# A change to a kernel

A Trainium2 kernel in raw Bass. Each change is traced through the code before it is run; then its result is given, and at the end why.

## The inputs

From the reference program:

~~~python
D_MODEL = 1024
BATCH = 1
SEQ = 256
DEPTH = 1
GRID_W = 64
CTX_LEN = 256
N_MIXERS = 2
N_A_LAYERS = (DEPTH + N_MIXERS - 1) // N_MIXERS
N_B_LAYERS = DEPTH // N_MIXERS
EPS = 1e-6
HG_EXPAND = 128
HG_HEADS = D_MODEL // HG_EXPAND
HG_DK = HG_EXPAND
HG_DV = D_MODEL // HG_HEADS
HG_F = HG_HEADS * HG_DK
CHUNK = 64
D_RNN = D_MODEL
LRU_BLOCKS = 4
LRU_BW = D_RNN // LRU_BLOCKS
LRU_CONV_W = 4
LRU_C = 8.0
D_FF = 2816
FFN_CONV_W = 3
RET_HEADS = 4
RET_DK = 128
RET_DV = 256
RET_CHUNK = 128
SWA_HEADS = 8
SWA_KV_HEADS = 2
SWA_DH = 64
WINDOW = 128
D_FF_2 = 4 * D_MODEL
RET_QK = RET_HEADS * RET_DK
RET_V = RET_HEADS * RET_DV
SWA_Q = SWA_HEADS * SWA_DH
SWA_KV = SWA_KV_HEADS * SWA_DH
IN_SPLITS = (RET_QK, RET_QK, RET_V, RET_V, SWA_Q, SWA_KV, SWA_KV, D_MODEL, D_MODEL)
D_IN = sum(IN_SPLITS)
SPLIT_IDX = tuple(int(i) for i in np.cumsum(IN_SPLITS)[:-1])
_drawn_inputs = setup_inputs
def setup_inputs(seed=0):
    out = dict(first_inputs(seed))
    for name, value in second_inputs(seed + 1).items():
        if name != "x":
            out[name + "_2"] = value
    return out
def setup_inputs(seed=0):
    import zlib
    import numpy as np
    out = dict(_drawn_inputs(seed))
    spreads = {}
    factors = {'hg_lb_logits': 8.0,
     'hg_gnorm': 2.758,
     'ffn_conv_b': 2.94,
     'sinks_2': 3.299,
     'post_mix_norm_2': 3.718,
     'pre_mlp_norm_2': 12.264,
     'post_mlp_norm_2': 15.99}
    for name, (base, spread) in spreads.items():
        noise = np.random.default_rng([zlib.crc32(name.encode()), seed]).standard_normal(out[name].shape)
        drawn = base * np.exp(spread * noise) if base else spread * noise
        out[name] = __import__('jax').numpy.asarray(drawn.astype(out[name].dtype))
    for name, factor in factors.items():
        out[name] = (out[name] * factor).astype(out[name].dtype)
    return out
~~~

## The kernel

This version passes the check below. Parts that the changes do not touch are left out, as marked.

~~~python
from contextlib import ExitStack
import numpy as np
import concourse.bass as bass
from concourse import mybir
F32 = mybir.dt.float32
F32R = mybir.dt.float32r
I32 = mybir.dt.int32
ACT = mybir.ActivationFunctionType
ALU = mybir.AluOpType
AX = mybir.AxisListType.X
P = 128
D = 1024
KT = D // P
T = 256
TC = 2 * T
EPS = 1e-6
RING = 4
# ... lines 18 to 23 stand in the diff
NCH = T // CH
D_FF = 2816
JF = D_FF // P
R_HEADS = 4
R_DV = 256
S_HEADS = 8
S_DH = 64
D_FF2 = 4096
JM = D_FF2 // P
# ... lines 33 to 41 left out
N_MLP = N_MOUT + KT
N_ALL = N_MLP + 2 * JM
T_QS, T_KS, T_VS, T_QR, T_KR, T_VR, T_GR, T_GS, T_GT = 0, 4, 5, 6, 10, 14, 22, 30, 38
# ... lines 45 to 51 left out
N_PAR = _at
CON = {"ident": 0, "ones": P, "scan": 2 * P, "decay": 2 * P + 2 * TC, "dist": 2 * P + 2 * TC + 3 * P * R_HEADS}
N_CON = CON["dist"] + 3 * P
ARENA = 14080
FAR = 1e30
def constants():
# ... lines 58 to 67 left out
    for h in range(R_HEADS):
        lg = np.log(np.float32(1.0) - np.exp2(np.float32(-5.0 - h)))
        d0 = np.where(i >= j, np.exp(lg * np.maximum(i - j, 0)), 0.0)
        at = CON["decay"] + 3 * P * h
# ... lines 72 to 76 left out
    prev = np.where(k > q, q + P - k, FAR)
# ... lines 78 to 85 left out
HIGH_BANKS = (4, 5, 6, 7)
# ... lines 87 to 95 left out
class Chunk:
    def __init__(self, base, m=0, i=0, per=0):
        assert per % RING == 0
        self.n = i * per + (base + m)
        self.slot = (base + m) % RING
        self.round = i * (per // RING) + (base + m) // RING
        self.least = base + m
def build(nc, tok_in, cc_in, ada_in, stream_in, par_in, con_in, msk_in, sink_in, out):
    ctx = ExitStack()
    with ctx:
# ... lines 106 to 108 left out
        def S(name):
            if name not in sems:
                sems[name] = ctx.enter_context(nc.semaphore(name))
            return sems[name]
        raw = [sb(f"raw{i}", D) for i in range(RING)]
        w_hi = [sb(f"w_hi{i}", D, F32R) for i in range(RING)]
        w_lo = [sb(f"w_lo{i}", D, F32R) for i in range(RING)]
        con = sb("con", N_CON)
        msk = sb("msk", 4 * CH, I32)
        par = sb("par", N_PAR)
        sink = sb("sink", S_HEADS)
        cc = sb("cc", 2 * KT)
        xres = sb("xres", KT * T)
        tok = sb("tok", KT * TC)
        wide = sb("wide", KT * TC)
        h_hi = sb("h_hi", KT * TC, F32R)
        h_lo = sb("h_lo", KT * TC, F32R)
# ... lines 126 to 129 left out
        psum = [ctx.enter_context(nc.psum_tensor(f"bank{i}", [P, 512], F32)) for i in range(8)]
        ident = con[:, 0:P]
        ones = con[:, P:2 * P]
        scan_mask = [con[:, CON["scan"] + d * TC:CON["scan"] + (d + 1) * TC] for d in range(2)]
        dist = con[:, CON["dist"]:CON["dist"] + 3 * P]
        used = [0]
        def part(cols):
            used[0] += cols
            assert used[0] <= ARENA
            return arena[:, used[0] - cols:used[0]]
        def p1(name, k=0, n=1):
            return par[:, bass.ds(k + PAR[name], n)]
# ... lines 142 to 146 left out
        cs = tiny(2 * KT)
# ... lines 148 to 150 left out
        lb_m = tiny(16)
        lb_d = tiny(32)
        mod = tiny(ADA)
        mod_c = tiny(ADA_FIRST)
        gain_l = tiny(KT)
        gain_c = tiny(KT)
        gain_2 = tiny(KT)
        sink_neg = tiny(S_HEADS)
        s_max = [tiny(2) for _ in range(2)]
        s_neg = [tiny(2) for _ in range(2)]
        s_sum = [tiny(2) for _ in range(2)]
        s_sink = [tiny(2) for _ in range(2)]
        s_den = [tiny(2) for _ in range(2)]
        v_mean = tiny(8)
        rstd = part(TC)
# ... lines 166 to 175 stand in the diff
        sc_T = part(8 * CH)
        v_cur = part(4 * P)
        o_sq = part(T)
# ... lines 179 to 184 stand in the diff
        u_f = [part(T) for _ in range(2)]
        m_relu = [part(T) for _ in range(2)]
        used[0] = TC
        s_q = part(4 * T)
        s_k = part(T)
        s_v = part(T)
        r_q = part(4 * T)
        r_k = part(4 * T)
        r_v = part(8 * T)
        gate_r = part(8 * T)
# ... lines 195 to 210 left out
        def gate_dst(t):
            dst, k = (silu_g, t - T_GR) if t < T_GS else (gate_s, t - T_GS) if t < T_GT else (gate_r, t - T_GT)
# ... lines 213 to 215 left out
        e_qe = wide[:, 512:1024]
        e_ke = wide[:, 1024:1536]
        e_qd = wide[:, 1536:2048]
        e_kd = wide[:, 2048:3072]
        v_T = [wide[:, 3072:3584], wide[:, 3584:4096]]
        def kv_at(d, s):
            c = s - 1 if d == 0 else NCH - s
            col = 0 if s == 0 else {(0, 1): 1, (0, 3): 2, (1, 2): 3, (0, 2): 1, (1, 1): 2, (1, 3): 3}[d, s]
            return psum[6 + (d if s == 0 else c % 2)][:, col * P:(col + 1) * P]
        v_all = tok
# ... lines 226 to 232 stand in the diff
        def lo(dve, c):
            if c.least >= N_ALL:
                return
            dve.wait_ge(S("split_hi"), c.n + 1)
            dve.tensor_tensor(w_lo[c.slot][:, :], raw[c.slot][:, :], w_hi[c.slot][:, :].bitcast(F32),
                              ALU.subtract).then_inc(S("split_lo"), 1)
        def three(pe, dst, w, cols, a_hi, a_lo, start, stop):
            hi_w, lo_w = w_hi[w][:, cols], w_lo[w][:, cols]
            pe.matmul(dst, hi_w, a_hi, start=start, stop=False, skip_group_check=True)
            pe.matmul(dst, hi_w, a_lo, start=False, stop=False, skip_group_check=True)
            return pe.matmul(dst, lo_w, a_hi, start=False, stop=stop, skip_group_check=True)
        def column_tile(pe, c, dst, width, n_tok, input_tiles=None, halfway=None):
            pe.wait_ge(S("split_lo"), c.n + 1)
            for k in range(KT):
                if input_tiles is not None:
                    pe.wait_ge(S("h_lo"), input_tiles + k + 1)
                last = three(pe, dst, c.slot, slice(k * P, k * P + P), h_hi[:, k * width:k * width + n_tok],
# ... lines 250 to 252 left out
            last.then_inc(S("multiplied"), 1)
        def row_tile(pe, c, banks, a_hi, a_lo, first, stop):
            pe.wait_ge(S("split_lo"), c.n + 1)
            for m in range(KT):
                last = three(pe, psum[banks[m // 2]][:, (m % 2) * T:(m % 2) * T + T], c.slot,
# ... lines 258 to 261 left out
        def by_tile(x, n=KT):
            return x.rearrange("p (k t) -> p k t", k=n)
        def over_tiles(x, n=KT):
            return x.rearrange("p (o t) -> p o t", o=1).broadcast_to([P, n, x.shape[1]])
        def norm_sum(pe, k, bank=7):
            for m in range(KT):
                pe.wait_ge(S("norm_squares"), k * KT + m + 1)
                last = pe.matmul(psum[bank][:, 0:T], ones, wide[:, m * T:m * T + T], start=m == 0, stop=m == KT - 1)
            last.then_inc(S("norm_summed"), 1)
        def norm_mean(dve, k, bank=7):
# ... lines 272 to 292 left out
        def split_h_hi(act, q, shift=None):
            for m in range(KT):
                act.wait_ge(S("h_full"), (q - 1) * KT + m + 1)
                x, dst = normed[:, m * T:m * T + T], h_hi[:, m * T:m * T + T]
# ... lines 297 to 300 left out
        def norm_input(dve, k, q, gain, shift=None):
            dve.wait_ge(S("norm_rstd"), k + 1)
            behind = 2
            for m in range(KT + behind):
# ... lines 305 to 307 left out
                if m >= behind:
                    t = m - behind
                    x, dst = normed[:, t * T:t * T + T], h_lo[:, t * T:t * T + T]
                    high = h_hi[:, t * T:t * T + T].bitcast(F32)
                    dve.wait_ge(S("h_hi"), q * KT + t + 1)
                    if shift is None:
                        dve.tensor_tensor(dst, x, high, ALU.subtract).then_inc(S("h_lo"), 1)
                    else:
                        dve.scalar_tensor_tensor(dst, x, shift(t), high, ALU.add, ALU.subtract).then_inc(S("h_lo"), 1)
        def add_product(dve, gain, n_done, banks):
            dve.wait_ge(S("multiplied"), n_done)
            for m in range(KT):
                x = xres[:, m * T:m * T + T]
                dve.scalar_tensor_tensor(x, psum[banks[m // 2]][:, (m % 2) * T:(m % 2) * T + T], gain(m), x,
                                         ALU.mult, ALU.add).then_inc(S("residual"), 1)
        def add_normed_product(dve, k, gain, count, banks):
            dve.wait_ge(S("norm_rstd"), k + 1)
            for m in range(KT + 1):
                if m < KT:
                    dve.scalar_tensor_tensor(normed[:, m * T:m * T + T], psum[banks[m // 2]][:, (m % 2) * T:(m % 2) * T + T],
                                             gain(m), rstd[:, 0:T], ALU.mult, ALU.mult).then_inc(S("product_normed"), 1)
                if m >= 1:
                    dve.wait_ge(S("product_normed"), count * KT + m)
                    x = xres[:, (m - 1) * T:m * T]
                    dve.tensor_tensor(x, x, normed[:, (m - 1) * T:m * T], ALU.add).then_inc(S("residual"), 1)
        block = ctx.enter_context(nc.Block())
        @block.sync
        def _(sp):
            def load(src, row, slot):
# ... lines 337 to 353 stand in the diff
                sp.dma_start(out[:, x], xres[:, x]).then_inc(S("stored"), 16)
# ... lines 355 to 389 stand in the diff
                if h >= 1:
                    act.wait_ge(S("multiplied"), h)
# ... lines 392 to 397 stand in the diff
                log_exp_tables(act)
                act.wait_ge(S("f"), h * 2 + 2)
                act.activation(f_buf, f_buf, ACT.Ln).then_inc(S("log_f"), 1)
            def exps(h, old):
                act.wait_ge(S("scanned"), h * 2 + 2)
                if old:
                    act.wait_ge(S("k_d"), h)
# ... lines 405 to 407 left out
                for d in range(2):
                    total = d * TC + (TC - 1 if d == 0 else T)
                    act.activation(e_kd[:, d * TC + T:(d + 1) * TC], b_buf[:, d * TC + T:(d + 1) * TC], ACT.Exp,
                                   scale=-1.0, bias=b_buf[:, total:total + 1]).then_inc(S("e_kc"), 1)
                act.wait_ge(S("d1"), h * 2 + 2)
                act.activation(e_qe, d1, ACT.Exp).then_inc(S("e_qe"), 1)
                act.activation(e_ke, d1, ACT.Exp, scale=-1.0).then_inc(S("e_ke"), 1)
                act.wait_ge(S("d3"), h * 2 + 2)
                x = e_kd.rearrange("p (d t) -> p d t", d=2)[:, :, 0:T]
                act.activation(x, x, ACT.Exp).then_inc(S("e_kd"), 1)
            def out_squares(h):
                act.wait_ge(S("o"), h + 1)
                act.activation(o_sq, psum[5][:, T:2 * T], ACT.Square).then_inc(S("o_squares"), 1)
# ... lines 421 to 590 left out
            def mlp_tile(t, p, s, n_done, has_old):
# ... lines 592 to 596 left out
                act.activation(y_hi[:, s * T:s * T + T], u_f[p], ACT.Copy).then_inc(S("m_hi"), 1)
# ... lines 598 to 603 left out
            with act.Fori(0, (JM - MLP_PEEL) // 4 - 1) as i:
                for u in range(4):
# ... lines 606 to 608 left out
                    hi(act, Chunk(mlp_first(MLP_PEEL), 2 * u + 1 + AHEAD, i, 8))
            for j in range(JM - 4, JM):
                hi(act, Chunk(mlp_first(j), AHEAD))
                mlp_tile(j - 1, (j - 1) % 2, (j - 1) % 4, mlp_first(j - 1) + 1, True)
                hi(act, Chunk(mlp_first(j), 1 + AHEAD))
            mlp_tile(JM - 1, (JM - 1) % 2, (JM - 1) % 4, mlp_first(JM - 1) + 1, True)
            square_banks(act, N_ALL, LOW_BANKS)
# ... lines 616 to 639 stand in the diff
                        pe.wait_ge(S("v_T"), h - 1)
                    column_tile(pe, Chunk(N_V, h), psum[h % 2][:, :], TC, TC, input_tiles=0 if h == 0 else None)
                if h >= 1:
                    pe.wait_ge(S("v_T"), h)
                    if h >= 3:
                        pe.wait_ge(S("v"), h - 2)
                    for b in range(4):
# ... lines 647 to 652 stand in the diff
            def turn(p, part_, bank):
# ... lines 654 to 660 stand in the diff
                    behind, ahead = (HALF, 0) if d == 0 else (0, HALF)
                    for c in range(NCH):
# ... lines 663 to 672 stand in the diff
                pe.wait_ge(S("k_dT"), h * 2 + 2)
                pe.wait_ge(S("v_cur"), h + 1)
                for d in range(2):
# ... lines 676 to 679 left out
                    for s in range(1, NCH):
                        c = s - 1 if d == 0 else NCH - s
                        rows = slice(CH * (c % 2), CH * (c % 2) + CH)
                        x = (2 * d + c // 2) * P
                        last = pe.matmul(kv_at(d, s), k_dT[rows, x:x + P], v_cur[rows, (c // 2) * P:(c // 2 + 1) * P],
                                         start=True, stop=True, skip_group_check=True)
                last.then_inc(S("kv"), 1)
            def outputs(h, p):
                pe.wait_ge(S("masked"), h * 2 + 2)
                pe.wait_ge(S("state"), h * 8 + 8)
                for c in range(NCH):
                    dst = psum[5][:, T + c * CH:T + (c + 1) * CH]
                    for d in range(2):
# ... lines 693 to 696 left out
                        last = pe.matmul(dst, state[:, (4 * d + pos) * P:(4 * d + pos + 1) * P],
# ... lines 698 to 744 left out
            pe.wait_ge(S("k_d"), HEADS)
# ... lines 746 to 750 left out
            turn(1, 1, 3)
            out_row(4)
            key_values(HEADS - 1)
# ... lines 754 to 759 stand in the diff
            def ffn_up(j, p, c, has_old, first=False):
# ... lines 761 to 766 stand in the diff
                row_tile(pe, c, LOW_BANKS, y_hi[:, s * T:s * T + T], y_lo[:, s * T:s * T + T], first, last)
            for j in range(FFN_PEEL):
                c = ffn_first(j)
# ... lines 770 to 772 left out
            with pe.Fori(0, (JF - FFN_PEEL) // 4) as i:
# ... lines 774 to 782 left out
            def turn_values(t):
# ... lines 784 to 787 left out
                for b in range(2):
                    last = pe.transpose(psum[4 + v % 2][:, b * P:b * P + P], v_tmp[v % 2][:, b * P:b * P + P], ident)
                last.then_inc(S("v2_turned"), 1)
            def swa_scores(e):
                g, x = e // 4, (e % 4) * T
                rows = slice(S_DH * g, S_DH * g + S_DH)
# ... lines 794 to 797 left out
                dst = psum[5 + e % 2]
                pe.matmul(dst[:, 0:P], s_q[rows, x:x + P], s_k[rows, 0:P], start=True, stop=True, skip_group_check=True)
                pe.matmul(dst[:, P:3 * P], s_q[rows, x + P:x + T], s_k[rows, 0:T], start=True, stop=True,
                          skip_group_check=True).then_inc(S("s_scores"), 1)
            def turn_probs(e):
# ... lines 803 to 805 left out
                for b in range(3):
                    last = pe.transpose(psum[7][:, b * P:b * P + P], s_p[e % 2][:, b * P:b * P + P], ident)
# ... lines 808 to 819 left out
            def ret_scores(r):
                dst = psum[5 + r % 2]
# ... lines 822 to 900 left out
            with pe.Fori(0, (JM - MLP_PEEL) // 4) as i:
# ... lines 902 to 904 left out
                    mlp_down(i * 4 + (j - 2), (j - 2) % 4, Chunk(mlp_first(MLP_PEEL), 2 * u + 1, i, 8), False, False)
            for t in range(JM - 2, JM):
                mlp_down(t, t % 4, Chunk(N_ALL - JM + t), False, t == JM - 1)
# ... lines 908 to 921 stand in the diff
            dve.wait_ge(S("lb_exp"), 1)
            dve.tensor_tensor(lb_m, lb_d[:, 0:16], lb_d[:, 16:32], ALU.add).then_inc(S("lb_sum"), 1)
            dve.wait_ge(S("lb_sum"), 1)
            dve.reciprocal(lb_m, lb_m).then_inc(S("lb_r"), 1)
            dve.wait_ge(S("lb_r"), 1)
            dve.tensor_tensor(lb, lb_d[:, 0:16], lb_m, ALU.mult).then_inc(S("lb"), 1)
# ... lines 928 to 971 stand in the diff
                return x.rearrange("p (c t) -> p c t", c=NCH)
            def distances(h):
                dve.wait_ge(S("scanned"), h * 2 + 2)
                for d in range(2):
                    b = chunks(b_buf[:, d * TC:d * TC + T])
                    at = CH // 2 if d == 0 else CH - 1 - CH // 2
                    dve.tensor_tensor(chunks(d1[:, d * T:(d + 1) * T]), b, b[:, :, at:at + 1].broadcast_to([P, NCH, CH]),
                                      ALU.subtract).then_inc(S("d1"), 1)
                for d in range(2):
                    b = chunks(b_buf[:, d * TC:d * TC + T])
                    at = CH - 1 if d == 0 else 0
                    dve.tensor_tensor(chunks(e_kd[:, d * TC:d * TC + T]), b[:, :, at:at + 1].broadcast_to([P, NCH, CH]), b,
                                      ALU.subtract).then_inc(S("d3"), 1)
# ... lines 985 to 987 left out
            def scale_qk(h, p):
                dve.wait_ge(S("qg"), h + 1)
                q = over_tiles(qg[p][:, 0:T], 2)
# ... lines 991 to 1002 stand in the diff
            def out_gated(h, p):
                dve.wait_ge(S("o_rstd"), h + 1)
                dve.tensor_tensor(o_n, psum[5][:, T:2 * T], o_rs, ALU.mult).then_inc(S("o_n"), 1)
                dve.wait_ge(S("o_n"), h + 1)
                dve.scalar_tensor_tensor(y_f, o_n, p1("gnorm"), qg[p][:, T:2 * T], ALU.mult, ALU.mult).then_inc(S("y_full"), 1)
            def out_lo(h):
                dve.wait_ge(S("y_hi"), h + 1)
                dve.tensor_tensor(y_lo[:, bass.ds(h * T, T)], y_f, y_hi[:, bass.ds(h * T, T)].bitcast(F32),
                                  ALU.subtract).then_inc(S("y_lo"), 1)
            def forget(h):
                for d in range(2):
                    dve.wait_ge(S("f_sigmoid"), h * 2 + (d + 1))
                    x = f_buf[:, d * TC:(d + 1) * TC]
                    dve.tensor_scalar(x, x, lb_om[:, bass.ds(h + d * HEADS, 1)], lb[:, bass.ds(h + d * HEADS, 1)],
                                      ALU.mult, ALU.add).then_inc(S("f"), 1)
            def values_and_mask(h, old):
# ... lines 1019 to 1021 left out
                dve.tensor_copy(v_cur, v_all[:, bass.ds(h * 512, 512)]).then_inc(S("v_cur"), 1)
                for odd in range(2):
                    rows = slice(CH * odd, CH * odd + CH)
                    dst = sc_T.rearrange("p (n q t) -> p n q t", q=2, t=CH)[rows, :, odd, :]
                    dve.copy_predicated(dst, by_tile(msk[rows, :], 4), by_tile(psum[5][rows, 0:T], 4)).then_inc(S("masked"), 1)
            def states(h):
                dve.wait_ge(S("kv"), h + 1)
                for s in range(NCH):
                    for d in range(2):
                        dst = state[:, (4 * d + s) * P:(4 * d + s + 1) * P]
# ... lines 1032 to 1040 left out
            def scan(h):
                dve.wait_ge(S("log_f"), h + 1)
                dve.tensor_tensor_scan(b_buf[:, 0:TC], scan_mask[0], f_buf[:, 0:TC], 0.0, ALU.mult, ALU.add).then_inc(S("scanned"), 1)
                dve.tensor_tensor_scan(b_buf[:, TC:2 * TC][:, ::-1], scan_mask[1], f_buf[:, TC:2 * TC][:, ::-1], 0.0,
                                       ALU.mult, ALU.add).then_inc(S("scanned"), 1)
            def head(h, u, at, prev, prev2):
# ... lines 1047 to 1054 left out
                lo(dve, at(1 + AHEAD))
# ... lines 1056 to 1058 left out
                if prev:
                    values_and_mask(h - 1, prev2)
                if prev2:
                    out_lo(h - 2)
                lo(dve, at(2 + AHEAD))
# ... lines 1064 to 1071 stand in the diff
                for u in range(2):
                    head(i * 2 + (2 + u), u, lambda m: Chunk(N_HEAD + 8, 4 * u + m, i, 8), True, True)
            silu_qg(HEADS - 1, 1)
            scan(HEADS - 1)
            distances(HEADS - 1)
            lo(dve, Chunk(N_HOUT, 2))
            scale_qk(HEADS - 1, 1)
            lo(dve, Chunk(N_HOUT, 3))
            lo(dve, Chunk(N_HOUT, 4))
# ... lines 1081 to 1084 left out
            lo(dve, Chunk(N_HOUT, 6))
            out_lo(HEADS - 2)
            lo(dve, Chunk(N_HOUT, 7))
            states(HEADS - 1)
            lo(dve, Chunk(N_FFN))
            lo(dve, Chunk(N_FFN, 1))
            out_mean(HEADS - 1, psum[3][:, 0:T])
# ... lines 1092 to 1097 stand in the diff
            def ffn_tile(t, p, s):
                for half in range(2):
                    z = psum[4 + 2 * half + p]
                    x = conv[p][half]
                    dve.wait_ge(S("conv_mid"), t * 2 + (1 + half))
                    dve.scalar_tensor_tensor(x[:, 1:T], z[:, 0:T - 1], p1("conv_w", t + half * JF), x[:, 1:T],
                                             ALU.mult, ALU.add).then_inc(S("conv_left"), 1)
                for half in range(2):
# ... lines 1106 to 1108 left out
                    dve.scalar_tensor_tensor(x[:, 0:T - 1], z[:, 1:T], p1("conv_w", t + (4 * JF + half * JF)), x[:, 0:T - 1],
                                             ALU.mult, ALU.add).then_inc(S("conv"), 1)
# ... lines 1111 to 1114 left out
                dve.tensor_tensor(y_lo[:, s * T:s * T + T], u_f[p], y_hi[:, s * T:s * T + T].bitcast(F32),
                                  ALU.subtract).then_inc(S("u_lo"), 1)
# ... lines 1117 to 1289 left out
def _columns(w):
    n = w.shape[1]
    return w.reshape(KT, P, n // P, P).transpose(2, 1, 0, 3).reshape(n // P, P, D)
def _rows(w):
    return w.reshape(-1, P, D)
def _vec(v):
    return v.reshape(-1, P).T
def _tiles(x):
    return x.T.reshape(KT, P, -1).transpose(1, 0, 2)
def kernel(**inputs):
    import concourse.bacc as bacc
    from concourse.bass_utils import run_bass_kernel_spmd as run
    a = {k: np.asarray(v) for k, v in inputs.items()}
# ... lines 1303 to 1309 stand in the diff
    down = _rows(a["ffn_w_down"][0])
    ffn = []
    for j in range(JF + 2):
# ... lines 1313 to 1315 left out
    edges = np.cumsum([0, 512, 512, 1024, 1024, 512, 128, 128, D, D])
    r_q, r_k, r_v, r_g, s_q, s_k, s_v, g_r, g_s = (w2[:, i:j] for i, j in zip(edges[:-1], edges[1:]))
    s_q = s_q.reshape(D, 2, 4, S_DH).transpose(0, 2, 1, 3).reshape(D, 512)
# ... lines 1319 to 1327 left out
    par = np.concatenate([_vec(v) for v in (
# ... lines 1329 to 1331 left out
    con, msk = constants()
# ... lines 1333 to 1341 left out
~~~

## The check

Each version is built for the chip and then run in the instruction-level simulator with its race detector on. The run must end, and the outputs must be finite and agree with the reference within bounds. A version can fail by a data race, a semaphore race, a deadlock, NaN or inf, wrong values, a read of memory that it has not written, or a refusal by the build. The simulator fills memory that was never written with NaN and refuses most reads of bytes that still belong to an earlier tile.

## Change 1, to the kernel above

~~~diff
--- before.py
+++ after.py
@@ -18,6 +18,7 @@
 AHEAD = 2
 ADA = 6 * KT
 ADA_FIRST = 2 * KT
+GROUPS = 3
 HEADS = 8
 CH = 64
 HALF = CH // 2
@@ -166,10 +167,10 @@
         f_buf = part(2 * TC)
         b_buf = part(2 * TC)
         k_buf = part(2 * TC)
-        q_e = [part(2 * T) for _ in range(2)]
+        q_e = part(2 * T)
         q_d = [part(2 * T) for _ in range(2)]
-        k_e = [part(2 * T) for _ in range(2)]
-        k_d = [part(2 * TC) for _ in range(2)]
+        k_e = part(2 * T)
+        k_d = part(2 * TC)
         qg = [part(2 * T) for _ in range(2)]
         k_dT = part(8 * P)
         state = part(8 * P)
@@ -179,6 +180,14 @@
         o_rs = part(T)
         o_n = part(T)
         y_f = part(T)
+        gate2_sum = part(D)
+        gate2_raw = part(D)
+        used[0] = TC
+        mod_sum = [part(D) for _ in range(GROUPS)]
+        mod_raw = [part(D) for _ in range(2 * GROUPS)]
+        assert used[0] <= 9728
+        mod_rows = mod_raw[0]
+        mod_rows2 = mod_raw[1]
         used[0] = TC
         conv = [[part(T) for _ in range(2)] for _ in range(2)]
         f_silu = [part(T) for _ in range(2)]
@@ -226,7 +235,7 @@
         def hi(act, c):
             if c.least >= N_ALL:
                 return
-            act.wait_ge(S(f"loaded{c.slot}"), c.round * 16 + 16 * (ADA // RING + 1))
+            act.wait_ge(S(f"loaded{c.slot}"), c.round * 16 + 16 * (ADA_FIRST // RING + 1))
             if c.least >= RING:
                 act.wait_ge(S("multiplied"), c.n - (RING - 1))
             act.activation(w_hi[c.slot][:, :], raw[c.slot][:, :], ACT.Copy).then_inc(S("split_hi"), 1)
@@ -337,17 +346,39 @@
                 sp.dma_start(raw[slot][:, :], src[bass.ds(row, P), :]).then_inc(S(f"loaded{slot}"), 16)
             for a in range(RING):
                 load(ada_in, a * P, a)
-            with sp.Fori(1, ADA // RING) as i:
+            with sp.Fori(1, ADA_FIRST // RING) as i:
                 for u in range(RING):
                     sp.wait_ge(S("ada_done"), i * RING + (u + 1 - RING))
                     load(ada_in, i * (RING * P) + u * P, u)
             for n in range(RING):
-                sp.wait_ge(S("ada_done"), ADA - RING + 1 + n)
+                sp.wait_ge(S("ada_done"), ADA_FIRST - RING + 1 + n)
                 load(stream_in, n * P, n)
-            with sp.Fori(1, N_ALL // RING) as i:
+            for h in range(HEADS):
+                for g in range(GROUPS):
+                    n = GROUPS * h + g
+                    slot = n % (2 * GROUPS)
+                    if h >= 2:
+                        sp.wait_ge(S("mod_summed"), n - 2 * GROUPS + 1)
+                    elif slot < 2:
+                        sp.wait_ge(S("mod_turned"), 2)
+                    sp.dma_start(mod_raw[slot], ada_in[(ADA_FIRST + n) * P:(ADA_FIRST + n + 1) * P, :]).then_inc(
+                        S(f"mod_loaded{slot}"), 16)
+                sp.wait_ge(S("split_lo"), h + 1)
+                load(stream_in, (RING + h) * P, (RING + h) % RING)
+            gate2_row = (ADA_FIRST + GROUPS * KT) * P
+            def load_stream(i):
                 for u in range(RING):
                     sp.wait_ge(S("split_lo"), i * RING + (u + 1 - RING))
                     load(stream_in, i * (RING * P) + u * P, u)
+            i_head = (RING + HEADS) // RING
+            sp.dma_start(gate2_raw, ada_in[gate2_row:gate2_row + P, :]).then_inc(S("gate2_in"), 16)
+            load_stream(i_head)
+            with sp.Fori(1, HEADS) as h:
+                sp.wait_ge(S("gate2_summed"), h)
+                sp.dma_start(gate2_raw, ada_in[bass.ds(h * P + gate2_row, P), :]).then_inc(S("gate2_in"), 16)
+                load_stream(h + i_head)
+            with sp.Fori(i_head + HEADS, N_ALL // RING) as i:
+                load_stream(i)
             for half in range(2):
                 x = slice(half * 4 * T, half * 4 * T + 4 * T)
                 sp.wait_ge(S("residual"), 4 * KT + 4 * half + 4)
@@ -355,35 +386,42 @@
             sp.wait_ge(S("stored"), 32)
         @block.scalar
         def _(act):
-            act.dma_start(cc[:, :], cc_in).then_inc(S("small_in"), 16)
-            act.dma_start(par[:, :], par_in).then_inc(S("small_in"), 16)
-            act.dma_start(con[:, :], con_in).then_inc(S("con_in"), 16)
-            act.dma_start(tok[:, :], tok_in).then_inc(S("tok_in"), 16)
-            act.dma_start(by_tile(xres[:, :]), by_tile(tok_in)[:, :, 0:T]).then_inc(S("xres_in"), 16)
-            act.dma_start(msk[:, :], msk_in).then_inc(S("late_in"), 16)
-            act.dma_start(sink[:, :], sink_in.partition_broadcast(P)).then_inc(S("late_in"), 16)
+            act.dma_start(cc[:, :], cc_in).then_inc(S("cc_in"), 16)
+            act.dma_start(con[:, 0:2 * P], con_in[:, 0:2 * P]).then_inc(S("con_in"), 16)
+            for b in range(4):
+                x = slice(b * 2 * TC, (b + 1) * 2 * TC)
+                act.dma_start(tok[:, x], tok_in[:, x]).then_inc(S(f"tok_in{b}"), 16)
+            act.dma_start(par[:, :], par_in).then_inc(S("par_in"), 16)
             log_exp_tables(act)
-            act.wait_ge(S("small_in"), 32)
+            act.wait_ge(S("cc_in"), 16)
             act.activation(cs_e, cc[:, :], ACT.Exp, scale=-1.0).then_inc(S("cs_exp"), 1)
+            for b in range(4):
+                x = slice(b * 2 * TC, (b + 1) * 2 * TC)
+                act.wait_ge(S(f"tok_in{b}"), 16)
+                act.activation(wide[:, x], tok[:, x], ACT.Square).then_inc(S("tok_squares"), 1)
             act.wait_ge(S("lb_diff"), 1)
             act.activation(lb_d, lb_d, ACT.Exp).then_inc(S("lb_exp"), 1)
-            act.wait_ge(S("tok_in"), 16)
-            act.activation(wide[:, :], tok[:, :], ACT.Square).then_inc(S("tok_squares"), 1)
             act.wait_ge(S("tok_mean"), 1)
             act.activation(rstd, rstd, ACT.Ln).then_inc(S("tok_log"), 1)
             act.wait_ge(S("tok_log"), 1)
             act.activation(rstd, rstd, ACT.Exp, scale=-0.5).then_inc(S("tok_rstd"), 1)
-            act.wait_ge(S("gains"), 1)
+            for a, rows in enumerate((mod_rows, mod_rows2)):
+                act.wait_ge(S("ada_done"), (a + 1) * KT)
+                for b in range(2):
+                    act.activation(rows[0:2, b * 512:b * 512 + 512], psum[4 + 2 * a + b][0:2, :],
+                                   ACT.Copy).then_inc(S("mod_rows"), 1)
+            act.wait_ge(S("mod_first"), 1)
+            act.wait_ge(S("tok_normed"), 1)
             for k in range(KT):
-                x = tok[:, k * TC + T:(k + 1) * TC]
-                last = act.activation(x, x, ACT.Identity, scale=gain_c[:, k:k + 1], bias=mod_c[:, k:k + 1])
-            last.then_inc(S("ctx_modulated"), 1)
-            act.wait_ge(S("lat_modulated"), 1)
-            act.wait_ge(S("ctx_modulated"), 1)
-            for k in range(KT):
-                act.activation(h_hi[:, k * TC:(k + 1) * TC], tok[:, k * TC:(k + 1) * TC], ACT.Copy).then_inc(S("h_hi"), 1)
-            for n in range(AHEAD):
-                hi(act, Chunk(n))
+                for at, gain, shift in ((k * TC, gain_l, mod), (k * TC + T, gain_c, mod_c)):
+                    last = act.activation(h_hi[:, at:at + T], tok[:, at:at + T], ACT.Identity, scale=gain[:, k:k + 1],
+                                          bias=shift[:, k:k + 1])
+                last.then_inc(S("h_hi"), 1)
+                if k < AHEAD:
+                    hi(act, Chunk(k))
+            act.dma_start(con[:, 2 * P:N_CON], con_in[:, 2 * P:N_CON]).then_inc(S("con_late_in"), 16)
+            act.dma_start(msk[:, :], msk_in).then_inc(S("late_in"), 16)
+            act.dma_start(sink[:, :], sink_in.partition_broadcast(P)).then_inc(S("late_in"), 16)
             for h in range(HEADS + 1):
                 if h < HEADS:
                     hi(act, Chunk(N_V, h + AHEAD))
@@ -392,6 +430,7 @@
                     if h >= 3:
                         act.wait_ge(S("v_turned"), h - 2)
                     act.activation(v_T[(h - 1) % 2], psum[(h - 1) % 2][:, :], ACT.Copy).then_inc(S("v_T"), 1)
+            act.dma_start(by_tile(xres[:, :]), by_tile(tok_in)[:, :, 0:T]).then_inc(S("xres_in"), 16)
             def silu_parts(h, n_done):
                 act.wait_ge(S("multiplied"), n_done)
                 act.activation(qg_s, psum[2][:, :], ACT.Sigmoid).then_inc(S("qg_sigmoid"), 1)
@@ -616,24 +655,31 @@
             norm_rstd(act, 5)
         @block.tensor
         def _(pe):
+            pe.wait_ge(S("cs"), 1)
             pe.wait_ge(S("con_in"), 16)
-            pe.wait_ge(S("tok_squares"), 1)
-            for k in range(KT):
-                last = pe.matmul(psum[1][:, :], ones, wide[:, k * TC:(k + 1) * TC], start=k == 0, stop=k == KT - 1)
-            last.then_inc(S("tok_summed"), 1)
-            pe.wait_ge(S("cs"), 1)
-            def ada(bank, col, slot, rounds):
+            def ada(k, group, slot, rounds, first, last):
                 pe.wait_ge(S(f"loaded{slot}"), rounds * 16 + 16)
-                for k in range(KT):
-                    last = pe.matmul(psum[bank][:, bass.ds(col, 2)], raw[slot][:, k * P:k * P + P],
-                                     cs[:, 2 * k:2 * k + 2], start=k == 0, stop=k == KT - 1, skip_group_check=True)
-                last.then_inc(S("ada_done"), 1)
-            with pe.Fori(0, ADA_FIRST // RING) as i:
-                for u in range(RING):
-                    ada(0, i * (2 * RING) + 2 * u, u, i)
-            with pe.Fori(ADA_FIRST // RING, ADA // RING) as i:
-                for u in range(RING):
-                    ada(2, i * (2 * RING) + (2 * u - 2 * ADA_FIRST), u, i)
+                for b in range(2):
+                    done = pe.matmul(psum[4 + 2 * group + b][0:2, :], cs[:, 2 * k:2 * k + 2], raw[slot][:, b * 512:b * 512 + 512],
+                                     start=first, stop=last, skip_group_check=True)
+                done.then_inc(S("ada_done"), 1)
+            def turn_rows(rows, group):
+                pe.wait_ge(S("mod_rows"), 2 * group + 2)
+                for m in range(KT):
+                    col = 2 * (group * KT + m)
+                    last = pe.transpose(psum[0][:, col:col + 2], rows[0:2, m * P:m * P + P], ident[0:2, 0:2])
+                last.then_inc(S("mod_turned"), 1)
+            for a in range(ADA_FIRST):
+                ada(a % KT, a // KT, a % RING, a // RING, a % KT == 0, a % KT == KT - 1)
+                if a < 4:
+                    pe.wait_ge(S("tok_squares"), a + 1)
+                    for k in range(2 * a, 2 * a + 2):
+                        last = pe.matmul(psum[1][:, :], ones, wide[:, k * TC:(k + 1) * TC], start=k == 0, stop=k == KT - 1)
+                    if a == 3:
+                        last.then_inc(S("tok_summed"), 1)
+                if a == KT + 1:
+                    turn_rows(mod_rows, 0)
+            turn_rows(mod_rows2, 1)
             for h in range(HEADS + 1):
                 if h < HEADS:
                     if h >= 2:
@@ -647,6 +693,15 @@
                         last = pe.transpose(psum[3 + (h - 1) % 2][:, b * P:b * P + P],
                                             v_T[(h - 1) % 2][:, b * P:b * P + P], ident)
                     last.then_inc(S("v_turned"), 1)
+            def mod_columns(total, dst, col):
+                for m in range(KT):
+                    last = pe.matmul(dst[:, col + m:col + m + 1], total[:, m * P:m * P + P], ones[:, 0:1], start=True, stop=True,
+                                     skip_group_check=True)
+                return last
+            pe.wait_ge(S("mod_summed"), GROUPS * KT)
+            for g in range(GROUPS):
+                last = mod_columns(mod_sum[g], psum[2], g * KT)
+            last.then_inc(S("mod_columns"), 1)
             def out_sum(h, dst):
                 pe.wait_ge(S("o_squares"), h + 1)
                 pe.matmul(dst, ones, o_sq, start=True, stop=True, skip_group_check=True).then_inc(S("o_summed"), 1)
@@ -654,7 +709,7 @@
                 for d in range(2):
                     for b in range(2):
                         at = d * TC + part_ * T + b * P
-                        last = pe.transpose(psum[bank][:, (2 * d + b) * P:(2 * d + b + 1) * P], k_d[p][:, at:at + P], ident)
+                        last = pe.transpose(psum[bank][:, (2 * d + b) * P:(2 * d + b + 1) * P], k_d[:, at:at + P], ident)
                 last.then_inc(S("k_turned"), 1)
             def chunk_scores(p):
                 for d in range(2):
@@ -663,10 +718,10 @@
                         x = d * T + c * CH
                         y = (2 * d + c // 2) * CH
                         row = CH * (c % 2)
-                        pe.matmul(psum[5][row:row + CH, y + behind:y + behind + HALF], k_e[p][:, x:x + CH],
-                                  q_e[p][:, x + behind:x + behind + HALF], start=True, stop=True, skip_group_check=True)
+                        pe.matmul(psum[5][row:row + CH, y + behind:y + behind + HALF], k_e[:, x:x + CH],
+                                  q_e[:, x + behind:x + behind + HALF], start=True, stop=True, skip_group_check=True)
                         last = pe.matmul(psum[5][row + ahead:row + ahead + HALF, y + ahead:y + ahead + HALF],
-                                         k_e[p][:, x + ahead:x + ahead + HALF], q_e[p][:, x + ahead:x + ahead + HALF],
+                                         k_e[:, x + ahead:x + ahead + HALF], q_e[:, x + ahead:x + ahead + HALF],
                                          start=True, stop=True, skip_group_check=True)
                 last.then_inc(S("scores"), 1)
             def key_values(h):
@@ -754,6 +809,8 @@
             out_row(5)
             outputs(HEADS - 1, 1)
             out_row(6)
+            pe.wait_ge(S("gate2_summed"), HEADS)
+            mod_columns(gate2_sum, psum[6], 0).then_inc(S("gate2_columns"), 1)
             out_sum(HEADS - 1, psum[3][:, 0:T])
             out_row(7)
             norm_sum(pe, 0)
@@ -761,6 +818,8 @@
                 if has_old:
                     pe.wait_ge(S("conv"), j * 2 - 2)
                 column_tile(pe, c[0], psum[4 + p][:, 0:T], T, T, input_tiles=KT if first else None)
+                if first:
+                    pe.wait_ge(S("mod_gate2"), 1)
                 column_tile(pe, c[1], psum[6 + p][:, 0:T], T, T)
             def ffn_down(t, s, c, first, last):
                 pe.wait_ge(S("u_lo"), t + 1)
@@ -908,14 +967,14 @@
             norm_sum(pe, 5)
         @block.vector
         def _(dve):
-            dve.wait_ge(S("small_in"), 32)
-            dve.tensor_tensor(lb_m, p1("lb0", 0, 16), p1("lb1", 0, 16), ALU.max).then_inc(S("lb_max"), 1)
             dve.wait_ge(S("cs_exp"), 1)
             dve.tensor_scalar(cs_e, cs_e, 1.0, None, ALU.add).then_inc(S("cs_1"), 1)
             dve.wait_ge(S("cs_1"), 1)
             dve.reciprocal(cs_e, cs_e).then_inc(S("cs_r"), 1)
             dve.wait_ge(S("cs_r"), 1)
             dve.tensor_tensor(cs, cc[:, :], cs_e, ALU.mult).then_inc(S("cs"), 1)
+            dve.wait_ge(S("par_in"), 16)
+            dve.tensor_tensor(lb_m, p1("lb0", 0, 16), p1("lb1", 0, 16), ALU.max).then_inc(S("lb_max"), 1)
             dve.wait_ge(S("lb_max"), 1)
             dve.tensor_tensor(lb_d[:, 0:16], p1("lb0", 0, 16), lb_m, ALU.subtract)
             dve.tensor_tensor(lb_d[:, 16:32], p1("lb1", 0, 16), lb_m, ALU.subtract).then_inc(S("lb_diff"), 1)
@@ -928,44 +987,61 @@
             dve.wait_ge(S("lb"), 1)
             dve.tensor_scalar(lb_om, lb, -1.0, 1.0, ALU.mult, ALU.add).then_inc(S("lb_om"), 1)
             dve.memset(sc_T, 0.0)
-            dve.memset(psum[5][:, 0:T], 0.0).then_inc(S("scores_cleared"), 1)
             dve.wait_ge(S("tok_summed"), 1)
             dve.tensor_scalar(rstd, psum[1][:, :], 1.0 / D, EPS, ALU.mult, ALU.add).then_inc(S("tok_mean"), 1)
             dve.wait_ge(S("tok_rstd"), 1)
             dve.tensor_tensor(by_tile(tok[:, :]), by_tile(tok[:, :]), over_tiles(rstd), ALU.mult).then_inc(S("tok_normed"), 1)
-            dve.wait_ge(S("ada_done"), ADA_FIRST)
-            ps0 = psum[0][:, 0:2 * ADA_FIRST].rearrange("p (a w) -> p a w", w=2)
-            dve.tensor_tensor(mod[:, 0:ADA_FIRST], ps0[:, :, 0], p1("b_ada", 0, ADA_FIRST), ALU.add)
-            dve.tensor_tensor(mod_c, ps0[:, :, 1], p1("b_ada", 0, ADA_FIRST), ALU.add).then_inc(S("mod_first"), 1)
+            ps0 = psum[0][:, 0:2 * ADA_FIRST].rearrange("p (g m w) -> p g m w", g=2, w=2)
+            dve.wait_ge(S("mod_turned"), 1)
+            for w, scale in ((0, mod), (1, mod_c)):
+                dve.tensor_tensor(scale[:, KT:2 * KT], ps0[:, 0, :, w], p1("b_ada", KT, KT), ALU.add).then_inc(S("scale_first"), 1)
+            dve.wait_ge(S("scale_first"), 2)
+            for gain, scale in ((gain_l, mod), (gain_c, mod_c)):
+                dve.scalar_tensor_tensor(gain, scale[:, KT:2 * KT], 1.0, p1("norm1", 0, KT), ALU.add, ALU.mult)
+            dve.wait_ge(S("mod_turned"), 2)
+            for w, shift in ((0, mod), (1, mod_c)):
+                last = dve.tensor_tensor(shift[:, 0:KT], ps0[:, 1, :, w], p1("b_ada", 0, KT), ALU.add)
+            last.then_inc(S("mod_first"), 1)
             dve.wait_ge(S("mod_first"), 1)
-            dve.scalar_tensor_tensor(gain_l, mod[:, KT:2 * KT], 1.0, p1("norm1", 0, KT), ALU.add, ALU.mult)
-            dve.scalar_tensor_tensor(gain_c, mod_c[:, KT:2 * KT], 1.0, p1("norm1", 0, KT), ALU.add,
-                                     ALU.mult).then_inc(S("gains"), 1)
-            dve.wait_ge(S("gains"), 1)
             dve.wait_ge(S("tok_normed"), 1)
-            for k in range(KT):
-                x = tok[:, k * TC:k * TC + T]
-                last = dve.tensor_scalar(x, x, gain_l[:, k:k + 1], mod[:, k:k + 1], ALU.mult, ALU.add)
-            last.then_inc(S("lat_modulated"), 1)
-            for k in range(KT):
-                dve.wait_ge(S("h_hi"), k + 1)
-                dve.tensor_tensor(h_lo[:, k * TC:(k + 1) * TC], tok[:, k * TC:(k + 1) * TC],
-                                  h_hi[:, k * TC:(k + 1) * TC].bitcast(F32), ALU.subtract).then_inc(S("h_lo"), 1)
-            dve.wait_ge(S("ada_done"), ADA)
-            ps2 = psum[2][:, 0:2 * (ADA - ADA_FIRST)].rearrange("p (a w) -> p a w", w=2)
-            dve.tensor_tensor(mod[:, ADA_FIRST:ADA], ps2[:, :, 0], p1("b_ada", ADA_FIRST, ADA - ADA_FIRST),
-                              ALU.add).then_inc(S("mod_late"), 1)
-            dve.wait_ge(S("mod_late"), 1)
-            dve.scalar_tensor_tensor(gain_2, mod[:, 4 * KT:5 * KT], 1.0, p1("norm2", 0, KT), ALU.add,
-                                     ALU.mult).then_inc(S("gain_2"), 1)
-            for n in range(AHEAD):
-                lo(dve, Chunk(n))
+            for k in range(KT + 1):
+                if k < KT:
+                    dve.wait_ge(S("h_hi"), k + 1)
+                    for at, gain, shift in ((k * TC, gain_l, mod), (k * TC + T, gain_c, mod_c)):
+                        last = dve.tensor_scalar(tok[:, at:at + T], tok[:, at:at + T], gain[:, k:k + 1], shift[:, k:k + 1],
+                                                 ALU.mult, ALU.add)
+                    last.then_inc(S("modulated"), 1)
+                if k >= 1:
+                    dve.wait_ge(S("modulated"), k)
+                    x = slice((k - 1) * TC, k * TC)
+                    dve.tensor_tensor(h_lo[:, x], tok[:, x], h_hi[:, x].bitcast(F32), ALU.subtract).then_inc(S("h_lo"), 1)
+                if k < AHEAD:
+                    lo(dve, Chunk(k))
+            def mod_row(k, dst, src, first):
+                c_k = cs[:, bass.ds(2 * k, 1)]
+                if first:
+                    return dve.tensor_scalar(dst, src, c_k, None, ALU.mult)
+                return dve.scalar_tensor_tensor(dst, src, c_k, dst, ALU.mult, ALU.add)
             for h in range(HEADS + 1):
                 if h < HEADS:
                     lo(dve, Chunk(N_V, h + AHEAD))
                 if h >= 1:
                     dve.wait_ge(S("v_turned"), h)
                     dve.tensor_copy(v_all[:, (h - 1) * 512:h * 512], psum[3 + (h - 1) % 2][:, :]).then_inc(S("v"), 1)
+                for g in range(GROUPS if h < HEADS else 0):
+                    n = GROUPS * h + g
+                    slot = n % (2 * GROUPS)
+                    dve.wait_ge(S(f"mod_loaded{slot}"), 16 * (h // 2 + 1))
+                    if h >= 1:
+                        dve.wait_ge(S("mod_summed"), n - GROUPS + 1)
+                    mod_row(h, mod_sum[g], mod_raw[slot], h == 0).then_inc(S("mod_summed"), 1)
+            dve.memset(psum[5][:, 0:T], 0.0).then_inc(S("scores_cleared"), 1)
+            late = slice(ADA_FIRST, ADA_FIRST + GROUPS * KT)
+            dve.wait_ge(S("mod_columns"), 1)
+            dve.tensor_tensor(mod[:, late], psum[2][:, 0:GROUPS * KT], p1("b_ada", ADA_FIRST, GROUPS * KT),
+                              ALU.add).then_inc(S("mod_late"), 1)
+            dve.wait_ge(S("mod_late"), 1)
+            dve.scalar_tensor_tensor(gain_2, mod[:, 4 * KT:5 * KT], 1.0, p1("norm2", 0, KT), ALU.add, ALU.mult)
             def split2(x):
                 return x.rearrange("p (d t) -> p d t", d=2)
             def chunks(x):
@@ -991,12 +1067,12 @@
                 dve.wait_ge(S("e_qd"), h + 1)
                 dve.tensor_tensor(split2(q_d[p]), split2(e_qd), q, ALU.mult)
                 dve.wait_ge(S("e_qe"), h + 1)
-                dve.tensor_tensor(split2(q_e[p]), split2(e_qe), q, ALU.mult)
+                dve.tensor_tensor(split2(q_e), split2(e_qe), q, ALU.mult)
                 dve.wait_ge(S("e_ke"), h + 1)
                 dve.wait_ge(S("k"), h + 1)
-                dve.tensor_tensor(split2(k_e[p]), split2(e_ke), split2(k_buf)[:, :, 0:T], ALU.mult)
+                dve.tensor_tensor(split2(k_e), split2(e_ke), split2(k_buf)[:, :, 0:T], ALU.mult)
                 dve.wait_ge(S("e_kd"), h + 1)
-                dve.tensor_tensor(k_d[p], e_kd, k_buf, ALU.mult).then_inc(S("k_d"), 1)
+                dve.tensor_tensor(k_d, e_kd, k_buf, ALU.mult).then_inc(S("k_d"), 1)
             def out_mean(h, total):
                 dve.wait_ge(S("o_summed"), h + 1)
                 dve.tensor_scalar(o_rs, total, 1.0 / P, EPS, ALU.mult, ALU.add).then_inc(S("o_mean"), 1)
@@ -1064,8 +1140,12 @@
                 if prev:
                     states(h - 1)
                 lo(dve, at(3 + AHEAD))
+                dve.wait_ge(S("gate2_in"), h * 16 + 16)
+                if prev:
+                    dve.wait_ge(S("gate2_summed"), h)
+                mod_row(h, gate2_sum, gate2_raw, not prev).then_inc(S("gate2_summed"), 1)
             dve.wait_ge(S("late_in"), 32)
-            dve.wait_ge(S("con_in"), 16)
+            dve.wait_ge(S("con_late_in"), 16)
             for h in range(2):
                 head(h, h, lambda m: Chunk(N_HEAD, 4 * h + m), h >= 1, False)
             with dve.Fori(0, (HEADS - 2) // 2) as i:
@@ -1092,6 +1172,8 @@
             out_gated(HEADS - 1, 1)
             out_lo(HEADS - 1)
             dve.wait_ge(S("xres_in"), 16)
+            dve.wait_ge(S("gate2_columns"), 1)
+            dve.tensor_tensor(mod[:, 5 * KT:ADA], psum[6][:, 0:KT], p1("b_ada", 5 * KT, KT), ALU.add).then_inc(S("mod_gate2"), 1)
             add_product(dve, lambda m: mod[:, 2 * KT + m:2 * KT + m + 1], N_FFN, HOUT_BANKS)
             norm_mean(dve, 0)
             norm_input(dve, 0, 1, lambda m: gain_2[:, m:m + 1], lambda m: mod[:, 3 * KT + m:3 * KT + m + 1])
@@ -1303,7 +1385,8 @@
     x, ctx = _tiles(a["x"][0]), _tiles(a["ctx"][0])
     tok = np.concatenate([x, ctx], axis=2).reshape(P, KT * TC)
     cc = np.stack([_vec(a["c"][0]), _vec(a["c_ctx"])], axis=2).reshape(P, 2 * KT)
-    ada = _columns(a["w_ada"][0])
+    w = a["w_ada"][0].reshape(KT, P, 6, D)
+    ada = np.concatenate([w[:, :, 1], w[:, :, 0], w[:, :, 2:5].transpose(0, 2, 1, 3).reshape(GROUPS * KT, P, D), w[:, :, 5]])
     hg = _columns(a["hg_w_in"][0]).reshape(5, HEADS, P, D)
     heads = np.stack([hg[1], hg[2], hg[0], hg[4]], axis=1).reshape(4 * HEADS, P, D)
     up = _columns(a["ffn_w_up"][0]).reshape(2, JF, P, D)
~~~

### Trace

1. The diff in order.
 - `GROUPS = 3`.
 - `q_e`, `k_e`, `k_d` become single buffers. `gate2_sum`/`gate2_raw` follow `y_f`. `mod_sum` (3) and `mod_raw` (6) overlay the arena from `TC`.
 - `hi` waits with base `ADA_FIRST // RING + 1`.
 - sync: 16 ada loads, 24 `mod_raw` loads interleaved with stream chunks 4..11, then `gate2_raw` rows.
 - scalar: split loads, squares in four parts, `mod_rows` copies out of banks 4-7, `h_hi` by Identity.
 - tensor: row-form ada, `turn_rows`, `mod_columns`, gate columns in bank 6.
 - vector: reordered prologue, `mod_row` sums, gate sums per head.
 - host: `ada` layout.

2. Arena bytes. Columns from the start: rstd 512; f, b, k 3×1024 = 3072 → 3584; q_e 512 → 4096; q_d 1024 → 5120; k_e 512 → 5632; k_d 1024 → 6656; qg 1024 → 7680; k_dT 1024 → 8704; state 1024 → 9728; sc_T 512 → 10240; v_cur 512 → 10752; o_sq 256 → 11008. Lines 179 to 181 are partly hidden; then o_rs, o_n, y_f 768 and gate2 2048 give at least 13824. The limit is 14080, so 256 columns remain for a hidden part. The old total was 12544 + 768 = 13312 plus the hidden part, with the three removals counted: 512+512+1024 = 2048 removed and 2048 added. The total is unchanged, so the assert holds as before.

3. Overlay: 512 + 3×1024 + 6×1024 = 9728, equal to the assert. It ends where `state` ends, below `sc_T` (9728..10240). `dve.memset(sc_T, 0.0)` is therefore untouched. `rstd` sits at 0..512, also untouched.

4. Single `k_d`, `q_e`, `k_e`: does head h+1 overwrite while PE still reads h? `scale_qk(h)` writes `k_d`. PE transposes `k_d` by `turn` and reads `k_e` in `chunk_scores`. In `head`, `scale_qk(h)` stands before `values_and_mask(h - 1)`, whose wait on `scores` is hidden. Does `scale_qk(h)` wait for `scores` of h-1? The printed body waits on `qg`, `e_qd`, `e_qe`, `e_ke`, `k`, `e_kd` only. The chain has to come through one of these or through an earlier wait of the vector engine.

5. Chain through the Activation engine: `exps(h, old)` waits `scanned` ≥ 2h+2 and, if old, `k_d` ≥ h. `e_qe` waits `d1`. These are vector signals. `e_kd` waits `d3`. Whether one carries PE's completion of `turn(1, ...)` or of `chunk_scores` for h-1 rests on the order of the vector engine's calls, partly left out. `qg` depends on `multiplied` for the q tile of head h through `silu_parts(h, n_done)`. PE issues column tiles in order, so the wait on `multiplied` for head h's last-needed tile carries all PE work issued before that tile; the Trainium skill's TensorE page says matmuls complete in program order. Whether `chunk_scores(h-1)` and both turns stand before that tile is in hidden lines 698 to 744.

6. The tail gives a partial view. PE: `pe.wait_ge(S("k_d"), HEADS)`, hidden lines 746 to 750, then `turn(1, 1, 3)`, `out_row(4)`, `key_values(HEADS - 1)`. So the turns and scores of head h follow `k_d` ≥ h+1. In a loop body, head h+1's tiles are interleaved: stream order per head is hg[1], hg[2], hg[0], hg[4], that is two forget tiles, q and gate. In the tail, `out_row(4)` stands after `turn(1)`; rows 0 to 3 precede or accompany scores and turn(0).

7. By analogy with the vector order: `lo(at(1+AHEAD))`, then `scale_qk(h)` presumably, `lo(at(2+AHEAD))` after `values_and_mask(h-1)`. The tail places `scale_qk(HEADS - 1)` after `lo(Chunk(N_HOUT, 2))`. `values_and_mask(h-1)` waits for scores h-1 somewhere, and hidden line 1047 to 1054 holds `silu_qg(h)`, `scan`, `distances`. The k chunk needs `k` ≥ h+1, made from `f`, after tiles 0 and 1 of head h. `qg_s` reads bank 2, whose tile is q or gate, tiles 2 and 3 of head h, so `qg(h)` implies `multiplied` through all four tiles of head h.

8. When does PE issue the turns of h-1 relative to tile 3 of head h? In the passing code `exps(h, old)` waits `k_d` ≥ h, so `k_d(h-1)` precedes `e_qe(h)`. PE work for h-1 must begin after `k_d(h-1)`, which vector signals at the end of head h-1's step, after tile 3 of h-1. Then vector awaits `silu_qg(h)`, needing head h's tiles. If tiles of h and the scores of h-1 interleave, part of h-1's turns may come after tile 3, as the vector processes `values_and_mask(h-1)` after `scale_qk(h)`. The old code held two copies, which covered this. The call sites and the waits here are left out.

9. `gate2_raw`/`gate2_sum`: vector writes the sum with `gate2_summed`, sync waits `gate2_summed` ≥ h before reloading. `gate2_in` is waited at 16(h+1) with a single DMA in flight. `load_stream(h + i_head)`: i_head = 3, stream rounds 3..10 cover head tiles 12..43. Head h vector emits `lo` to chunk 8+4h+3+AHEAD = 13+4h before waiting for gate row h. Sync needs `split_lo` ≥ 4i-3+u; for h+3 that is 4h+9..4h+12, met by lo of chunk 4h+11. Row h+1 is loaded after it, so no cycle forms.

10. `mod_raw` stage: h=0 n=0,1 wait `mod_turned` ≥ 2 because `mod_rows` is `mod_raw[0]`, `mod_rows2` is `mod_raw[1]`. Slots 2..5 are free. For h=1, slots 3,4,5. For h=2, n=6, slot 0 waits `mod_summed` ≥ 1. Vector at h waits slot value 16(h//2+1): h=2 → 32. Good. Sync's `split_lo` ≥ h+1 loads chunk 4+h; vector lo(2+h) at h needs chunks loaded earlier: chunk 4 is needed at h=2, loaded at h=0. The last is chunk 11 at h=7, with `split_lo` ≥ 8, given by lo at h=5.

11. The overlay against heads: vector's first head writes `f_buf` after its own sums, but PE reads `mod_sum` in `mod_columns`. Vector waits `mod_columns` ≥ 1 before going on. Activation writes `f_buf` and `k_buf` for head 0 after `multiplied`, which PE issues after `mod_columns`; `mod_raw` at columns 3584..9728 was last read by vector, covered by `mod_summed` ≥ 24 on PE. Bank 2 columns 0..23: head 0's q tile goes into `psum[2]`, and vector reads it in `mod_late`. Hidden PE lines decide the wait; PE's q tile is head 0's third and no printed wait ties it to `mod_late`. Previously the same read had to precede head tiles through `lo`. Now `lo` for head chunks: loop ends at lo(N_V+9), i.e. chunk 9. The q tile is chunk 10, whose `lo` is vector-issued in `head` after the bank 2 read, and vector is FIFO with the later increment. That closes it.

12. Prologue banks: 4-7 row sums copied by Activation; group 0 uses 4,5 and `v_T` transposes reach bank 4 only after `h_hi`/`lo`. Bank 5 memset stands after the V loop, later than the copy. Row output `[0:2, :]` and identity `[0:2, 0:2]` share K=2. Bank 0 transposes with a start flag never lose data, since nothing accumulates there. Bank 0 while vector reads group 0 columns: `mod_turned` ≥ 1 admits the vector read at the time PE issues `turn_rows(mod_rows2, 1)` into bank 0. Is that ordered? `turn_rows(…, 1)` waits `mod_rows` ≥ 4, from Activation. Activation's copies wait on `ada_done` ≥ 16, not on vector. So vector's `scale_first` read of `psum[0]` and PE's second transposes, same bank and partitions, have nothing between them. The Trainium skill's PSUM page says such a pair on one bank × quadrant collides even at disjoint columns.

13. Could another chain order it? Vector reads bank 0 after `tok_normed`, itself after `tok_rstd`. PE's remaining path is `loaded` slots and `mod_rows`; none needs `scale_first`. The Activation copies come after `tok_rstd`, while vector still normalises 4096 columns, so PE may be writing just as vector reads. The access is unordered on every schedule, though disjoint in bytes.

14. Weighing: the bank 0 pair is visible in printed lines and precedes the heads; the single `k_d`/`k_e` rests on hidden order. The forecast is a race report on PSUM bank 0, with the single-buffer reuse as a second possible race.

Verdict before the run: it fails with a data race (chance of passing: 30 in 100).

### Result

The version failed with a data race.

~~~text
PsumBankConflict: PSUM bank conflict (core 0): PE WRITE(bank0) and the earlier DVE READ(bank0) both use PSUM bank 0, partitions 0-31, and nothing orders them: the earlier instruction is DVE instruction #15 and engine PE is only synchronized with DVE instructions through #12.
Prior Instruction I-6368 : DVE TensorTensor out=[dt.float32@small_set+168:[[512, 128], [1, 8]]] in=[dt.float32@bank0_set+1:[[512, 128], [2, 8]], dt.float32@par_set+24:[[313, 128], [1, 8]]] op=AluOpType.add  update:S[scale_first]++1
Current Instruction I-1848 :  PE Matmult wait:S[mod_rows]>=4 out=[dt.float32@bank0_set+16:[[512, 128], [1, 2]]] in=[dt.float32@con_set:[[3200, 2], [1, 2]], dt.float32@arena_set+4608:[[14080, 2], [1, 128]]] start_tensor_calc=True stop_tensor_calc=True is_transpose=True tile_size=(32, 128) tile_position=(0, 0) 
~~~

## Trying a fix

Step 12 found it. The write at `S[mod_rows]>=4` is `turn_rows(mod_rows2, 1)`. DVE #15, reading `bank0_set+1`, is the second `scale_first` add; PE knows DVE only through #12. PE must wait for both `scale_first` increments, which keeps the row layout intact.

~~~diff
--- before.py
+++ after.py
@@ -680,4 +680,5 @@
                 if a == KT + 1:
                     turn_rows(mod_rows, 0)
+            pe.wait_ge(S("scale_first"), 2)
             turn_rows(mod_rows2, 1)
             for h in range(HEADS + 1):
~~~

Count 2 covers both reads of bank 0. They need only `tok_rstd` and `mod_turned` 1, both supplied before the new wait, so no cycle forms. Later bank 0 writes follow `h_lo`. The hidden risk is the single `k_d`, `q_e` and `k_e`: the vector tail suggests that each `scale_qk` comes after `states` of the previous head, whose `kv` wait covers PE's turns and scores. Left-out calls and numerical bounds remain the doubt. Chance of passing: 80 in 100.

The patched version passed the check.

The run confirms that the wait closes the race on bank 0; the patched version was not run on a chip. It cures the fault. It gives up the overlap of the second turn with the normalising and the `scale_first` adds; the loads into `mod_raw` slots 0 and 1 wait with it. For the last head the printed lines bear out the order of `scale_qk`: `head(HEADS - 1)` runs `states(HEADS - 2)`, and the tail runs `scale_qk(HEADS - 1)` after it. For the other heads that order rests on left-out lines.

## Why change 1 failed

The rule of the Trainium skill's PSUM page decides: two engines conflict on a bank and quadrant even at disjoint columns. By that page an actual overlap on a chip raises `PSUM_COLLISION` and mostly corrupts the read; whether the timing overlaps on a chip was not run. Before the change, the vector engine read bank 0 only after `ada_done` reached `ADA_FIRST`, so every write there was finished.

The trace in hindsight. The forecast was right. Step 12 decided it and step 13 confirmed that no other chain orders the pair.

Step 2 is false in two places. "The old total was 12544 + 768 = 13312": with `q_e`, `k_e` and `k_d` doubled, `o_sq` ended at 13056, so the old total was 13824, equal to the new one. "Lines 179 to 181 are partly hidden": the diff prints them as `o_rs`, `o_n` and `y_f`, so no hidden part exists.

Step 9 calls chunks 12 to 43 head tiles. With its own base of 8 and four tiles for each of eight heads, the head tiles end at 39, and 40 to 43 follow them. Step 12 says that Activation's copies do not wait on vector; they stand after the wait on `tok_mean`, which is a vector signal but comes before the bank 0 reads, so the conclusion holds.

Steps 4 to 8 rested on left-out lines. Steps 4, 7 and 8 put `scale_qk(h)` in `head(h)`, which the printed tail contradicts: it runs `silu_qg`, `scan`, `distances` and `scale_qk` for `HEADS - 1` after the loop whose last call is `head(HEADS - 1)`. So the call in `head(h)` would be `scale_qk(h - 1)`, before `values_and_mask(h - 1)`, and step 8 is wrong that the mask of h-1 comes after `scale_qk(h)`. The patched version keeps the single `q_e`, `k_e` and `k_d` and passes, so the simulator found no race there.

To carry over. When matmul or transpose results are packed in one PSUM bank and released to another engine in stages, check that each later TensorE write to that bank and a quadrant being read is ordered after the earlier reads, even at other columns.
